# A change to a kernel

A Trainium2 kernel in raw Bass. Each change is traced through the code before it is run; then its result is given, and at the end why.

## The inputs

From the reference program:

~~~python
D_MODEL = 2048
BATCH = 1
SEQ = 256
DEPTH = 2
CHUNK = 64
EXPAND = 2
D_INNER = EXPAND * D_MODEL
HEAD_DIM = 128
N_HEADS = D_INNER // HEAD_DIM
N_LEFT_CHUNKS = 8
BAND = (N_LEFT_CHUNKS + 1) * CHUNK
REL_CLIP = 256
N_REL = 2 * REL_CLIP + 1
Q_BLOCK = 128
N_A_LAYERS = DEPTH // 2
N_B_LAYERS = DEPTH - N_A_LAYERS
EPS = 1e-6
NEG_INF = -1e30
N_META = 16
D_MIX = D_MODEL
CONV_W = D_MIX // 4
CONV_K = 31
HEAD_DIM_2 = 64
N_HEADS_2 = (D_MIX // 2) // HEAD_DIM_2
N_KV = 4
GROUP = N_HEADS_2 // N_KV
ATT_W = N_HEADS_2 * HEAD_DIM_2
KV_W = N_KV * HEAD_DIM_2
WINDOW = 128
BLOCK = 128
ROT_DIM = HEAD_DIM_2 // 4
ROPE_THETA = 500000.0
LRU_W = D_MIX // 4
LRU_HEADS = 8
LRU_HEAD_DIM = LRU_W // LRU_HEADS
LRU_CONV_K = 4
LRU_C = 8.0
IN_WIDTHS = (CONV_W, CONV_W, CONV_W,
             ATT_W, KV_W, KV_W, ATT_W,
             LRU_W, LRU_W)
IN_TOTAL = sum(IN_WIDTHS)
OUT_IN = CONV_W + ATT_W + LRU_W
LN_EPS = 1e-5
DEEPNORM_ALPHA = (2.0 * DEPTH) ** 0.25
NEG_INF_2 = -1e30
def setup_inputs(seed=0):
    out = dict(first_inputs(seed))
    for name, value in second_inputs(seed + 1).items():
        if name != "x":
            out[name + "_2"] = value
    return out
def setup_inputs(seed=0):
    import zlib
    import numpy as np
    out = dict(_drawn_inputs(seed))
    spreads = {}
    factors = {'a_norm': 8.0,
     'a_rel_bias': 8.0,
     'kv_norm': 8.0,
     'f_w': 2.912,
     'b_norm': 8.0,
     'final_norm': 2.888,
     'ln_in_g_2': 2.863,
     'conv_dw_b_2': 8.0,
     'conv_ln_g_2': 52.633,
     'conv_ln_b_2': 52.553,
     'conv_pw_b_2': 38.531,
     'attn_sinks_2': 48.367,
     'lru_conv_b_2': 8.0,
     'lru_ba_2': 200.0,
     'lru_bx_2': 64.0,
     'ln_in_b_2': 4.008}
    for name, (base, spread) in spreads.items():
        noise = np.random.default_rng([zlib.crc32(name.encode()), seed]).standard_normal(out[name].shape)
        drawn = base * np.exp(spread * noise) if base else spread * noise
        out[name] = __import__('jax').numpy.asarray(drawn.astype(out[name].dtype))
    for name, factor in factors.items():
        out[name] = (out[name] * factor).astype(out[name].dtype)
    return out
~~~

## The kernel

This version passes the check below. Parts that the changes do not touch are left out, as marked.

~~~python
from contextlib import ExitStack
import concourse.bass as bass
from concourse import mybir
import itertools
import numpy as np
F32 = mybir.dt.float32
F32R = mybir.dt.float32r
ALU = mybir.AluOpType
ACT = mybir.ActivationFunctionType
AX_X = mybir.AxisListType.X
P = 128
D = 2048
KT = D // P
S = 256
META = 16
T = S + META
# ... lines 17 to 35 left out
DEPTH = 2
HD = 64
HEADS_2 = 16
PAIRS_2 = HEADS_2 // 2
KV_HEADS = 4
ROT = 16
TAPS = 31
CT = 4
# ... lines 44 to 50 left out
U_K, U_V, U_Q, U_PAIR, U_CGATE = 4, 5, 6, 10, 18
N_LRU, N_PW, LAYER_PIECES = 67, 84, 115
O_OUT, LAYER_OUTPUTS = 20, 28
# ... lines 54 to 71 left out
def shape_constants():
    q = np.arange(P)[:, None]
    k = np.arange(P)[None, :]
    parts = {}
    parts["ident"] = (q == k).astype(np.float32)
    parts["ones"] = np.ones((P, P), np.float32)
    parts["tri"] = (q <= k).astype(np.float32)
    head = np.arange(P) % 2
    parts["twice"] = (q == np.arange(4 * META)[None, :] // 2).astype(np.float32)
    parts["head_of"] = np.stack([(head == e).astype(np.float32) for e in range(2)], 1)
    chunked = np.where(k < (q // CHUNK + 1) * CHUNK, 0.0, NEG).astype(np.float32)
    causal = np.where(k <= q, 0.0, NEG).astype(np.float32)
    seen = np.zeros((P, P), np.float32)
    parts["mask_a"] = np.concatenate([chunked, seen, chunked], 1)
    parts["mask_b"] = np.concatenate([causal, seen, causal], 1)
    meta = np.zeros((P, META), np.float32)
    window = np.where(k > q, 0.0, NEG).astype(np.float32)
    parts["mask_2"] = -np.concatenate([meta, causal, meta, window, causal], 1)
    half = ROT // 2
# ... lines 91 to 115 stand in the diff
        columns += a.shape[1]
    return at, np.concatenate(list(parts.values()), 1)
class Region:
    def __init__(self, tensor):
        self.tensor, self.at = tensor, 0
    def take(self, *shape):
        n = int(np.prod(shape))
        flat = self.tensor[:, self.at:self.at + n]
        self.at += n
        assert self.at <= self.tensor.shape[1], self.at
        if len(shape) == 1:
            return flat
        names = "abc"[:len(shape)]
        sizes = {x: s for x, s in zip(names, shape)}
        return flat.rearrange(f"p ({' '.join(names)}) -> p {' '.join(names)}", **sizes)
class Steps:
    def __init__(self, engine, sem):
        self.engine, self.sem, self.base, self.done = engine, sem, 0, 0
# ... lines 134 to 142 left out
def build_program(nc, io, const_at):
    with ExitStack() as ctx:
        def sb(name, shape, dt=F32):
            return ctx.enter_context(nc.sbuf_tensor(name, shape, dt))
        def sem(name):
            return ctx.enter_context(nc.semaphore(name))
# ... lines 149 to 153 left out
        scratch = sb("scratch", [P, 18680])
        consts = sb("consts", [P, 2 * P])
        gains = sb("gains", [P, len(VECTORS) * KT])
        proj = ctx.enter_context(nc.psum_tensor("proj", [P, 4, 512], F32))
        ps_s = ctx.enter_context(nc.psum_tensor("ps_s", [P, 2, 512], F32))
        ps_t = ctx.enter_context(nc.psum_tensor("ps_t", [P, 2, 512], F32))
# ... lines 160 to 171 left out
        part = one.take(2, S)
# ... lines 173 to 188 left out
        before = p_t.rearrange("p a b -> p (a b)")
# ... lines 190 to 198 left out
        two = Region(scratch)
        slots = two.take(28, T)
        val, glu, a_gates = slots[:, 0:4, :], slots[:, 4:8, :], slots[:, 0:8, :]
        c_gates = slots[:, 0:4, :]
        att = slots[:, 8:16, :]
        k_spread = slots[:, 16:20, :]
        lru_r, r_gates = slots[:, 20:24, :], slots[:, 24:28, :]
        lru_t = slots[:, 16:20, :]
        r_pad = two.take(CT, T + 3)
        c_pad = two.take(CT, T + TAPS - 1)
        lru_i, lru_a = r_pad[:, :, 3:3 + T], c_pad[:, :, TAPS - 1:TAPS - 1 + T]
        v_all = two.take(2, KV_HEADS * HD)
        ptm = two.take(T)
# ... lines 212 to 219 stand in the diff
        temp0 = two.at
        s2 = two.take(146 + T, 2)
        pt2 = two.take(2, 384)
        sm_even = two.take(META + 1, 2)
        turn_t = two.take(2, T)
        v_turned_meta = turn_t.rearrange("p a b -> p (a b)")[:, 0:KV_HEADS * HD]
        rc = two.take(CT, T)
        c_mu, c_mean, c_rstd = turn_t[:, 0, :], turn_t[:, 1, :], turn_t[:, 0, :]
        spare = Region(scratch)
        spare.at = temp0
        k_raw = spare.take(2, T)
        v_raw = spare.take(2, T)
        spare.at = temp0
        tanh_2 = [rc, spare.take(CT, T)]
        two.at = max(one.at, two.at)
# ... lines 235 to 261 left out
        def token_rows(first, count):
            return x_res[:, first:first + count, META:T].rearrange("p k (t f) -> p t k f", t=2)
        sides = [operand[:, n * SIDE:(n + 1) * SIDE].rearrange("p (k n) -> p k n", n=RAW_T) for n in range(4)]
        raws = [sides[2 * l:2 * l + 2] for l in range(2)]
        norms = [sides[2 - 2 * l:4 - 2 * l] for l in range(2)]
# ... lines 267 to 272 stand in the diff
        pieces_used = sem("pieces_used")
        half_copied = sem("half_copied")
        proj_free = sem("proj_free")
# ... lines 276 to 332 left out
        consts_2_in = sem("consts_2_in")
# ... lines 334 to 353 left out
        glu_fixed = sem("glu_fixed")
        glu_tanh = sem("glu_tanh")
        val_fixed = sem("val_fixed")
        val_ready = sem("val_ready")
        kv_fixed = sem("kv_fixed")
# ... lines 359 to 371 stand in the diff
        neg_max_ready = sem("neg_max_ready")
        exp_2_done = sem("exp_2_done")
# ... lines 374 to 391 left out
        gate_used = sem("gate_used")
# ... lines 393 to 436 left out
        def _(sp):
# ... lines 438 to 449 left out
            for dst, name in ((tri, "tri"), (masks["A"], "mask_a"), (masks["B"], "mask_b")):
                at, n = const_at[name]
                sp.dma_start(dst, c[:, at:at + n]).then_inc(consts_in, 16)
# ... lines 453 to 475 left out
            for phase in phases:
# ... lines 477 to 479 left out
                load_pair(phase, 0, False, first=phase == "B")
# ... lines 481 to 483 left out
                with sp.Fori(0, OUT_N) as j:
                    for half in range(2):
                        load_unit(UNIT0[phase] + UNITS_ATT + 2 * j + half, w_out_of[phase], half * D, j * UNIT_N)
            sp.wait_ge(og_split, 16)
            sp.dma_start(meta_in, io["meta_tokens_2"]).then_inc(meta_landed, 16)
            for l in range(DEPTH):
# ... lines 490 to 497 stand in the diff
            def load_piece(src):
                p = next(next_piece)
# ... lines 500 to 502 left out
            def rows_of(w, chunk, column):
                rows = w[chunk * PK * P:(chunk + 1) * PK * P, column:column + UNIT_N]
                return rows.rearrange("(k p) n -> p k n", p=P)
            for l in range(DEPTH):
                w_in, w_out = io["w_in_2"][l], io["w_out_2"][l]
                for unit, column in enumerate(UNIT_COLUMNS):
                    for chunk in range(PIECES):
                        if unit == 16 and chunk == 3:
# ... lines 511 to 520 left out
                for j in range(2, OUT_N):
                    if l + 1 == DEPTH and j == 4:
                        sp.wait_ge(y_split, 7 * DEPTH)
                        for n, dst in ((0, gain_row), (1, shift_row)):
                            row = io["layer_rows"][l, n * KT:(n + 1) * KT, :].rearrange("(a r) p -> a (r p)", a=1)
                            sp.dma_start(dst, row.to_broadcast([P, D])).then_inc(final_rows_in, 16)
# ... lines 527 to 536 left out
        def _(pool):
            pool.wait_ge(consts_in, 16 * 5)
            for phase in phases:
                if phase == "B":
                    pool.wait_ge(cum_copied, 1)
                with pool.Fori(0, PAIRS) as i:
# ... lines 543 to 553 left out
                    else:
                        for t, cols, keys in ((0, slice(0, P), P), (1, slice(P, 384), S)):
                            m = pool.tensor_tensor(bias[:, :, cols], bias_raw[:, :, 0:keys],
                                                   cum_pair[:, t, :].unsqueeze(2).to_broadcast([P, 2, keys]), ALU.add)
                        m.then_inc(decay_ready, 1)
                        pool.wait_ge(decay_ready, i + 1)
                        m = pool.tensor_tensor(bias, bias, mask.unsqueeze(1).to_broadcast([P, 2, 384]), ALU.add)
                    m.then_inc(bias_ready, 1)
# ... lines 562 to 567 stand in the diff
                pool.tensor_tensor(lru_i, lru_i, rc, ALU.mult).then_inc(lru_ix, 1)
                pool.wait_ge(gate_used, 5 * l + 3)
# ... lines 570 to 575 stand in the diff
            act.sem_inc(o_2_taken, 1)
            def split_hi(unit, s):
                piece = unit * PIECES + s
# ... lines 579 to 581 left out
            def copy_half(last_unit, output, bank):
                act.wait_ge(pieces_used, PIECES * (last_unit + 2))
                act.wait_ge(proj_free, output + 2)
                act.activation(part, proj[:, 2 * bank:2 * bank + 2, S:512], ACT.Copy).then_inc(half_copied, 1)
            def scale_half_values(last_unit, bank):
                act.wait_ge(pieces_used, PIECES * (last_unit + 2))
                for t in range(2):
                    m = act.activation(part[:, t, :], proj[:, 2 * bank + t, S:512], ACT.Copy, scale=rstd_column[:, t:t + 1])
# ... lines 590 to 632 left out
            def pair(phase, i, last, first=False):
# ... lines 634 to 666 left out
                act.activation(p_t, ps_t[:, :, 0:384], ACT.Copy).then_inc(pt_ready, 1)
# ... lines 668 to 679 left out
            def raw_his(l, pairs):
                dst = raws[l][0]
# ... lines 682 to 688 left out
            for phase in phases:
                r = phases.index(phase)
                if phase == "B":
# ... lines 692 to 700 left out
                    act.activation(gate_t, gate_u, ACT.Exp, scale=-1.0).then_inc(gate_exp, 1)
# ... lines 702 to 750 left out
            def hi(count):
                for _ in range(count):
                    p = next(next_hi)
                    s = p % PIECES
                    act.wait_ge(raw_landed[s], 16 * (p // PIECES) + 16)
                    act.wait_ge(pieces_used, p + 1)
                    act.activation(w_hi[:, s], w_raw[:, s], ACT.Copy).then_inc(hi_ready, 1)
            for l in range(DEPTH):
                p0 = PIECE_2 + LAYER_PIECES * l
                o0 = OUTPUT_2 + LAYER_OUTPUTS * l
# ... lines 761 to 768 left out
                def take(unit, dst, scale=1.0, sides=None, cols=slice(0, T)):
                    output = o0 + unit
                    act.wait_ge(pieces_used, p0 + last_piece(unit) + 1 + PIECES)
                    act.wait_ge(proj_free, output + 2)
                    banks = proj[:, 2 * (output % 2):2 * (output % 2) + 2, :]
                    m = act.activation(dst[:, :, cols], banks[:, :, cols], ACT.Copy, scale=scale)
                    if sides is not None:
                        m = act.activation(sides, banks[:, :, T:RAW_T], ACT.Copy, scale=scale)
                    m.then_inc(proj_free, 1)
                def take_raw(unit):
                    dst = k_raw if unit == U_K else v_raw if unit == U_V else slots[:, 2 * unit:2 * unit + 2, :]
# ... lines 780 to 796 left out
                act.activation(ln_mu, ps_s[:, 0, 0:T], ACT.Copy, scale=1.0 / D).then_inc(ln_mu_ready, 1)
# ... lines 798 to 810 left out
                if l == 0:
                    act.wait_ge(rows_landed, 16 * 3 * DEPTH)
                    act.wait_ge(exp_lam_in, 1)
                    act.activation(small[:, 1], small[:, 0], ACT.Exp, scale=-1.0).then_inc(exp_lam, 1)
# ... lines 815 to 835 left out
                act.wait_ge(glu_fixed, l + 1)
# ... lines 837 to 840 left out
                def shift_kv(which, dst):
                    act.wait_ge(kv_fixed, 2 * l + which + 1)
# ... lines 843 to 849 stand in the diff
                hi(1)
                in_hi_of(3)
# ... lines 852 to 858 left out
                for t in range(CT):
                    b = VEC["conv_dw_b"] + t
# ... lines 861 to 874 stand in the diff
                                       scale=-1.0)
                    if l + 1 < DEPTH:
                        m = act.activation(sms[i % 2][0:META, META, :], sinks[0:META, l, head:head + 2], ACT.Copy, scale=-1.0)
                    m.then_inc(sinks_in, 1)
                def exponentials(i):
# ... lines 880 to 882 left out
                    for h in range(2):
                        act.activation(s2[:, 0:145, h], s2[:, 0:145, h], ACT.Exp, bias=neg_max[:, 0, h:h + 1], scale=-1.0,
                                       accum_out=sums_2[:, 0, h:h + 1])
                        m = act.activation(s2[:, 145:418, h], s2[:, 145:418, h], ACT.Exp, bias=neg_max[:, 1, h:h + 1], scale=-1.0,
                                           accum_out=sums_2[:, 1, h:h + 1])
                        if l + 1 < DEPTH:
                            m = act.activation(sm[0:META, :, h], sm[0:META, :, h], ACT.Exp, bias=neg_max[0:META, 2, h:h + 1],
                                               scale=-1.0, accum_out=sums_2[0:META, 2, h:h + 1])
# ... lines 891 to 901 left out
                def copy_turned(i):
# ... lines 903 to 907 left out
                    act.activation(pt2, ps_t[:, :, 0:384], ACT.Copy).then_inc(pt2_ready, 1)
# ... lines 909 to 914 left out
                def copy_head_outputs(i):
                    act.wait_ge(o_2_done, PAIRS_2 * l + i + 1)
                    act.activation(att[:, i, live], ps_t[:, 0, live], ACT.Copy).then_inc(o_2_taken, 1)
                def take_recurrent(t):
# ... lines 919 to 922 left out
                    banks = (ps_s, proj[:, 2 * ((o0 + 17) % 2):2 * ((o0 + 17) % 2) + 2], ps_t, ps_s)[t]
                    for n, dst in ((0, lru_r), (1, lru_i)):
                        column = VEC[("lru_ba", "lru_bx")[n]] + t
                        m = act.activation(dst[:, t, :], banks[:, n, 0:T], ACT.Identity, bias=vec[:, column:column + 1])
                    m.then_inc(lru_taken, 1)
                def hi_of(src, rows, cols=live):
                    act.activation(y_hi[:, rows, cols], src[:, :, cols], ACT.Copy).then_inc(y_hi_ready, 1)
                def gate_tanhs(count, src):
                    if count < 4:
                        act.wait_ge(proj_free, o0 + U_PAIR + 1 + 2 * count + 3)
                    if count > 2:
                        act.wait_ge(gate_used, 5 * l + count - 1 - (count > 3))
                    act.activation(gate_tanh_of[count - 1][:, :, live], src[:, :, live], ACT.Tanh).then_inc(gate_tanh, 1)
                act.wait_ge(v_turned, l + 1)
                set_sinks(0)
                for i in range(PAIRS_2):
                    unit = U_PAIR + i
                    hi(1)
                    if i >= 1:
                        copy_turned(i - 1)
                    if i == 7:
                        act.wait_ge(c_summed, l + 1)
                        act.activation(c_mu[:, live], conv_sums, ACT.Copy, scale=1.0 / CONV_D).then_inc(c_mu_ready, 1)
                    if i >= 1:
                        copy_turned_meta(i - 1)
                    if i == 2:
                        act.wait_ge(proj_free, o0 + U_PAIR + 1 + 3)
                        w = VEC["lru_conv_w"]
                        for t in range(CT):
                            b = VEC["lru_conv_b"] + t
                            m = act.activation(rc[:, t, :], r_pad[:, t, 0:T], ACT.Identity, scale=vec[:, w + t:w + t + 1],
# ... lines 954 to 966 left out
                    elif i >= 1:
# ... lines 968 to 971 left out
                    if i == 5:
                        act.wait_ge(rc_tap, 4 * l + 4)
                        hi_of(rc, slice(8, 12), slice(0, T))
                    hi(1)
# ... lines 976 to 981 stand in the diff
                    if i == 7:
                        act.wait_ge(lru_c_ready, 1)
                        act.wait_ge(lru_gates, l + 1)
                        act.wait_ge(scores_2_done, PAIRS_2 * l + 8)
                        for t in range(CT):
                            m = act.activation(lru_t[:, t, :], lru_r[:, t, :], ACT.Tanh, scale=lru_c8[:, 0, l, t:t + 1])
                        m.then_inc(lru_tanh, 1)
                        act.wait_ge(c_sq_summed, l + 1)
                        for t in range(CT):
                            m = act.activation(lru_a[:, t, :], lru_r[:, t, :], ACT.Exp, scale=lru_c8[:, 1, l, t:t + 1])
                        m.then_inc(lru_exp, 1)
                        act.wait_ge(lru_ix, l + 1)
                        gate_tanhs(2, a_gates[:, 0:4, :])
                    hi(1)
                    if i < 2:
# ... lines 997 to 1005 stand in the diff
                hi(1)
                copy_turned(7)
                copy_turned_meta(7)
                gate_tanhs(3, a_gates[:, 4:8, :])
# ... lines 1010 to 1015 left out
                hi_of(att[:, 0:4, :], slice(0, 4))
# ... lines 1017 to 1035 left out
                act.wait_ge(gate_used, 5 * l + 4)
                hi_of(conv, slice(12, 16))
                hi(3)
                act.wait_ge(proj_free, o0 + U_CGATE + 1 + 3)
# ... lines 1040 to 1043 left out
                for half in range(2):
                    act.wait_ge(pieces_used, p0 + N_PW + half + 1 + PIECES)
                    banks = (ps_t, ps_s)[half]
# ... lines 1047 to 1052 left out
                for half in range(2):
                    act.wait_ge(y_ready, 4 * l + 3 + half)
# ... lines 1055 to 1060 left out
                def chunk_stats(j):
                    z = token_rows(2 * j, 2)
                    act.wait_ge(proj_free, o0 + O_OUT + j + 3)
# ... lines 1064 to 1074 left out
                for j in range(OUT_N):
# ... lines 1076 to 1079 left out
                    if l + 1 < DEPTH:
                        act.wait_ge(proj_free, o0 + O_OUT + j + 3)
# ... lines 1082 to 1089 left out
            def last_chunk_stats(t):
# ... lines 1091 to 1093 left out
                act.wait_ge(proj_free, o0 + O_OUT + j + 3 + t)
# ... lines 1095 to 1107 left out
        def _(pe):
            pe.sem_inc(pieces_used, PIECES)
            def multiply(unit, bank, rhs, first=True, last=True, chunk_wait=None):
                for s in range(PIECES):
# ... lines 1112 to 1114 left out
                    for kk in range(PK):
                        k = s * PK + kk
                        for t in range(2):
                            cols = slice(t * P, (t + 1) * P)
# ... lines 1119 to 1162 left out
            def pair(phase, i, last, first=False):
# ... lines 1164 to 1174 left out
                multiply(unit + 1, 1, other, chunk_wait=first_wait if first else None)
# ... lines 1176 to 1238 left out
            for phase in phases:
# ... lines 1240 to 1255 left out
                def halves(j, bank, peeled=False, meta=False):
# ... lines 1257 to 1267 left out
                    multiply(unit + 1, bank, gated[:, KT:2 * KT], first=False, chunk_wait=wait)
# ... lines 1269 to 1293 left out
            for l in range(DEPTH):
                o0 = OUTPUT_2 + LAYER_OUTPUTS * l
                raw, norm, y = raws[l], norms[l], ys[l]
                live = slice(0 if l + 1 < DEPTH else META, T)
                conv_sums = proj[:, 2 * ((o0 + U_PAIR + 6) % 2) + 1, live]
                def pieces(output, operand_2, chunks, cols=live, halfway=None, counted=True):
                    bank = 2 * ((o0 + output) % 2)
                    for chunk in chunks:
                        if chunk == 0:
                            pe.wait_ge(proj_free, o0 + output + 1)
                        multiply_piece(proj[:, bank:bank + 2], operand_2, chunk, chunk == 0, chunk == PIECES - 1, cols, halfway,
                                       counted)
# ... lines 1306 to 1317 left out
                for chunk in range(PIECES):
                    pe.wait_ge(raw_split, OUT_N * l + 2 * chunk + 2)
                    pieces(0, raw, (chunk,), slice(0, RAW_T))
                    if chunk == 1:
                        mean_sums()
                pieces(1, raw, (0, 1, 2, 3), slice(0, RAW_T))
                pieces(2, raw, (0, 1, 2), slice(0, RAW_T))
                square_sums()
                pieces(2, raw, (3,), slice(0, RAW_T))
# ... lines 1327 to 1344 stand in the diff
                        for r in range(2):
                            m = pe.transpose(ps_t[:, r, t * P:(t + 1) * P], v_raw[:, t, META + r * P:META + (r + 1) * P], ident)
                    m.then_inc(v_turned, 1)
                def double_meta_values():
# ... lines 1349 to 1386 stand in the diff
                    k = [k_spread[HD * h:HD * h + HD, i // 2, :] for h in range(2)]
                    for h in range(2):
# ... lines 1389 to 1407 left out
                def turn_meta_probabilities(i):
# ... lines 1409 to 1411 left out
                    pe.wait_ge(proj_free, o0 + output + 3)
# ... lines 1413 to 1428 left out
                def recurrent_gates():
                    pe.wait_ge(y_split, 7 * l + 1)
                    pe.wait_ge(neg_max_ready, PAIRS_2 * l + 7)
                    pe.wait_ge(proj_free, o0 + 17 + 1)
                    s = next_split()
                    other = 2 * ((o0 + 17) % 2)
                    for t in range(CT):
                        banks = (ps_s, proj[:, other:other + 2], ps_t, ps_s)[t]
                        if t == 2:
                            pe.wait_ge(o_2_taken, PAIRS_2 * l + 7)
                        if t == 3:
                            pieces(U_PAIR + 6, norm, (3,), counted=False)
                            pe.wait_ge(lru_taken, CT * l + 1)
                        for side in range(2):
                            m = products(banks[:, side, 0:T], s, t, slice(side * P, (side + 1) * P),
# ... lines 1444 to 1447 left out
                for i in range(PAIRS_2):
                    unit = U_PAIR + i
                    cols = live if i >= 2 else slice(0, T)
                    if i == 7:
# ... lines 1452 to 1458 stand in the diff
                    turn_probabilities(i - 1)
                    score(i)
                    if i == 7:
                        pe.wait_ge(conv_tap, TAPS * (l + 1))
                        pe.wait_ge(proj_free, o0 + unit - 1 + 3)
# ... lines 1464 to 1466 left out
                    pieces(unit, norm, (1,), cols, halfway=lambda: turn_meta_probabilities(i - 1))
                    head_values(i - 1)
                    pieces(unit, norm, (2,), cols)
# ... lines 1470 to 1485 left out
                def token_pieces(output, groups):
                    bank = 2 * ((o0 + output) % 2)
                    for group in groups:
                        if group == 0:
                            pe.wait_ge(proj_free, o0 + output + 1)
# ... lines 1491 to 1547 left out
                if l + 1 == DEPTH:
                    output = O_OUT + OUT_N - 1
                    bank = 2 * ((o0 + output) % 2)
                    pe.wait_ge(proj_free, o0 + output + 1)
                    parts = []
# ... lines 1553 to 1572 left out
        def _(dve):
# ... lines 1574 to 1581 left out
            def take_output(output, bank, dst):
                dve.wait_ge(half_copied, output + 1)
                dve.tensor_tensor(dst, proj[:, 2 * bank:2 * bank + 2, 0:S], part, ALU.add).then_inc(proj_free, 1)
# ... lines 1585 to 1614 left out
            def h_los(first, vector, dst, pairs):
                for pair_of_tiles in pairs:
                    dve.wait_ge(h_hi, first + pair_of_tiles + 1)
# ... lines 1618 to 1643 left out
            def gated_lo(r, c):
                dve.wait_ge(og_hi, 8 * r + c + 1)
                chunk = slice(4 * c, 4 * c + 4)
# ... lines 1647 to 1706 left out
            def copy_meta_and_rows():
# ... lines 1708 to 1718 left out
                dve.tensor_copy(tap_columns.rearrange("p l n -> p (l n)"), ps_t[:, 0, 0:DEPTH * CONV_ROWS]).then_inc(rows_copied, 1)
# ... lines 1720 to 1851 left out
            def over(row, n):
                return row.unsqueeze(1).to_broadcast([P, n, row.shape[-1]])
# ... lines 1854 to 1861 left out
            for l in range(DEPTH):
                p0 = PIECE_2 + LAYER_PIECES * l
                o0 = OUTPUT_2 + LAYER_OUTPUTS * l
# ... lines 1865 to 1867 left out
                def centre(c):
# ... lines 1869 to 1875 left out
                    else:
                        chunk = x_res[:, 4 * c:4 * c + 4, :]
# ... lines 1878 to 1884 left out
                def scale(c):
                    chunk = x_res[:, 4 * c:4 * c + 4, :]
                    dve.tensor_tensor(chunk, chunk, over(ln_rstd, 4), ALU.mult).then_inc(ln_scaled, 1)
# ... lines 1888 to 1962 left out
                dve.wait_ge(proj_free, o0 + 3 + 3)
                fix(glu, 2, glu_fixed)
# ... lines 1965 to 1967 left out
                dve.wait_ge(proj_free, o0 + U_K + 3)
                fix(k_raw, U_K, kv_fixed)
                lo(1)
                scale(3)
                lo(1)
# ... lines 1973 to 1988 stand in the diff
                    for r in range(2):
                        dve.tensor_copy(v_all[:, r, :], ps_t[:, r, 0:2 * P]).then_inc(v_all_ready, 1)
                def spread_meta_values():
                    dve.wait_ge(v_meta_doubled, l + 1)
                    doubled = ps_s[0:2 * META, 1, 0:2 * P].rearrange("p (k d) -> p k d", d=HD)
                    for e in range(2):
# ... lines 1995 to 2011 stand in the diff
                        dve.wait_ge(conv_tap, TAPS * l + tap)
                        for t in range(CT):
# ... lines 2014 to 2018 left out
                lo(1)
                dve.wait_ge(glu_tanh, l + 1)
                dve.wait_ge(val_ready, l + 1)
# ... lines 2022 to 2034 stand in the diff
                lo(1)
                copy_values()
                lo(1)
# ... lines 2038 to 2050 stand in the diff
                    n = PAIRS_2 * l + i
                    dve.wait_ge(scores_2_done, n + 1)
                    by_head = s2.rearrange("p c h -> p h c")
                    meta_by_head = sms[i % 2][0:META].rearrange("p c h -> p h c")
                    dve.tensor_tensor(by_head[:, :, 0:144], mask_2[:, 0:144].unsqueeze(1).to_broadcast([P, 2, 144]),
                                      ps_s[:, :, 0:144], ALU.subtract)
                    m = dve.tensor_tensor(by_head[:, :, 146:418], mask_2[:, 144:416].unsqueeze(1).to_broadcast([P, 2, T]),
                                          ps_s[:, :, 144:416], ALU.subtract)
                    if l + 1 < DEPTH:
                        m = dve.tensor_tensor(meta_by_head[:, :, 0:META],
                                              mask_2[0:META, META:2 * META].unsqueeze(1).to_broadcast([META, 2, META]),
# ... lines 2062 to 2069 left out
                def recurrent_taps(tap):
                    w = VEC["lru_conv_w"] + CT * tap
                    dve.wait_ge(rc_tap, 4 * l + tap)
                    for t in range(CT):
                        m = dve.scalar_tensor_tensor(rc[:, t, :], r_pad[:, t, tap:tap + T], vec[:, w + t:w + t + 1], rc[:, t, :],
                                                     ALU.mult, ALU.add)
                    m.then_inc(rc_tap, 1)
                def y_lo_of(count, src, rows, cols=live):
                    dve.wait_ge(y_hi_ready, 7 * l + count)
                    return dve.tensor_tensor(y_lo[:, rows, cols], src[:, :, cols], y_hi[:, rows, cols].bitcast(F32), ALU.subtract)\
                              .then_inc(y_split, 1)
                conv_sums = proj[:, 2 * ((o0 + U_PAIR + 6) % 2) + 1, live]
                def silu_of(count, dst, half):
                    dve.wait_ge(gate_tanh, 5 * l + count)
                    dve.scalar_tensor_tensor(dst[:, :, live], gate_tanh_of[count - 1][:, :, live], 1.0, half[:, :, live], ALU.add, ALU.mult).then_inc(gate_used, 1)
                    dve.wait_ge(gate_used, 5 * l + count)
# ... lines 2086 to 2092 stand in the diff
                    taps_now = TAPS_DURING[3 + i]
                    add_taps(min(1, taps_now))
                    if i == 7:
                        dve.wait_ge(c_mu_ready, l + 1)
                        dve.tensor_tensor(conv[:, :, live], conv[:, :, live], over(c_mu[:, live], CT), ALU.subtract).then_inc(c_centred, 1)
# ... lines 2098 to 2121 left out
                    if i == 7:
                        silu_of(2, a_gates[:, 0:4, :], a_gates[:, 0:4, :])
                        dve.tensor_tensor(att[:, 0:4, live], att[:, 0:4, live], a_gates[:, 0:4, live], ALU.mult).then_inc(y_ready, 1)
# ... lines 2125 to 2135 left out
                dve.tensor_tensor(conv[:, :, live], conv[:, :, live], over(c_rstd[:, live], CT), ALU.mult).then_inc(c_scaled, 1)
# ... lines 2137 to 2158 left out
                for half in range(2):
                    rows = slice(2 * half, 2 * half + 2)
                    dve.wait_ge(pw_taken, 2 * l + half + 1)
# ... lines 2162 to 2196 left out
                for j in range(OUT_N):
# ... lines 2198 to 2203 left out
                    else:
# ... lines 2205 to 2208 left out
                        if j == 5:
                            dve.memset(shift_lhs[0:2], 1.0).then_inc(shift_lhs_ready, 1)
                            dve.wait_ge(final_rows_in, 16 * 3)
                            dve.wait_ge(proj_free, o0 + O_OUT + j + 3)
# ... lines 2213 to 2215 left out
                        if j == 6:
                            dve.wait_ge(proj_free, o0 + O_OUT + j + 3)
# ... lines 2218 to 2222 left out
            def last_rows(t):
# ... lines 2224 to 2226 left out
                dve.wait_ge(proj_free, o0 + O_OUT + last + 2)
# ... lines 2228 to 2230 left out
                dve.wait_ge(proj_free, o0 + O_OUT + last + 3 + t)
# ... lines 2232 to 2291 left out
def layout(inputs):
# ... lines 2293 to 2298 left out
    for g, name in enumerate(("lru_wa_2", "lru_wx_2")):
        w = inputs[name]
        for e in range(2):
            rows, cols = slice(64 * e, 64 * e + 64), slice(P * g + 64 * e, P * g + 64 * e + 64)
# ... lines 2303 to 2318 left out
~~~

## The check

Each version is built for the chip and then run in the instruction-level simulator with its race detector on. The run must end, and the outputs must be finite and agree with the reference within bounds. A version can fail by a data race, a semaphore race, a deadlock, NaN or inf, wrong values, a read of memory that it has not written, or a refusal by the build. The simulator fills memory that was never written with NaN and refuses most reads of bytes that still belong to an earlier tile.

## Change 1, to the kernel above

~~~diff
--- before.py
+++ after.py
@@ -91,25 +91,11 @@
     inv = (np.float32(500000.0) ** (-np.arange(half, dtype=np.float32) / np.float32(half))).astype(np.float32)
     angle = np.arange(T, dtype=np.float32)[None, :] * inv[:, None]
     cos, sin = np.ones((P, T), np.float32), np.zeros((P, T), np.float32)
-    partner = np.zeros(HD, int)
     for d in range(ROT):
-        partner[d] = d + half if d < half else d - half
         for e in range(2):
             cos[HD * e + d] = np.cos(angle[d % half])
             sin[HD * e + d] = np.sin(angle[d % half]) * (-1.0 if d < half else 1.0)
     parts["cos"], parts["sin"] = cos, sin
-    perm = np.zeros((P, P), np.float32)
-    spread = np.zeros((2, 2, P, P), np.float32)
-    for m in range(P):
-        d = m % HD
-        if d < ROT:
-            perm[HD * (m // HD) + partner[d], m] = 1.0
-        for e in range(2):
-            spread[e, 0, HD * e + d, m] = 1.0
-            if d < ROT:
-                spread[e, 1, HD * e + partner[d], m] = 1.0
-    parts["perm"] = perm
-    parts["spread"] = spread.reshape(4, P, P).transpose(1, 0, 2).reshape(P, 4 * P)
     at, columns = {}, 0
     for name, a in parts.items():
         at[name] = (columns, a.shape[1])
@@ -212,8 +198,6 @@
         two.at = 10752
         mask_2 = two.take(2 * META + 3 * P)
         cos, sin = two.take(T), two.take(T)
-        perm = two.take(P)
-        spread = two.take(4, P)
         twice, head_of = two.take(4 * META), two.take(2)
         conv = two.take(CT, T)
         v_meta = two.take(KV_HEADS, P)
@@ -267,6 +251,7 @@
         ys = raws
         gate_tanh_of = [a_gates[:, 4:8, :], tanh_2[0], tanh_2[0], tanh_2[1], tanh_2[0]]
         conv_squares = lru_a
+        partners = [rc[:, 0:2, :], rc[:, 2:4, :]]
         raw_landed = [sem(f"raw_landed_{s}") for s in range(PIECES)]
         hi_ready = sem("hi_ready")
         pieces_split = sem("pieces_split")
@@ -359,13 +344,12 @@
         kv_ready = sem("kv_ready")
         pads_ready = sem("pads_ready")
         conv_in = sem("conv_in")
-        kv_turned = sem("kv_turned")
-        k_spread_ready = sem("k_spread_ready")
+        partners_landed = [sem(f"partners_landed_{n}") for n in range(2)]
+        k_spread_landed = sem("k_spread_landed")
         v_turned = sem("v_turned")
         v_all_ready = sem("v_all_ready")
         v_meta_copied = sem("v_meta_copied")
         v_meta_doubled = sem("v_meta_doubled")
-        q_turned = sem("q_turned")
         q_rotated = sem("q_rotated")
         sinks_in = sem("sinks_in")
         scores_2_done = sem("scores_2_done")
@@ -490,8 +474,7 @@
                 sp.dma_start(rows_in[0:VEC_ROWS, 0, l, :], io["layer_rows"][l]).then_inc(rows_landed, 16)
                 sp.dma_start(rows_in[0:CONV_ROWS, 1, l, :], io["conv_rows"][l]).then_inc(rows_landed, 16)
                 sp.dma_start(sinks[:, l, :], io["attn_sinks_2"][l:l + 1, :].to_broadcast([P, HEADS_2])).then_inc(rows_landed, 16)
-            for dst, name in ((mask_2, "mask_2"), (cos, "cos"), (sin, "sin"), (perm, "perm"), (twice, "twice"),
-                              (head_of, "head_of"), (spread.rearrange("p a b -> p (a b)"), "spread")):
+            for dst, name in ((mask_2, "mask_2"), (cos, "cos"), (sin, "sin"), (twice, "twice"), (head_of, "head_of")):
                 at, n = const_at[name]
                 sp.dma_start(dst, io["shape_constants"][:, at:at + n]).then_inc(consts_2_in, 16)
             next_piece = itertools.count(PIECE_2)
@@ -562,6 +545,8 @@
             pool.wait_ge(sumsq_ready, 24)
             pool.memset(r_pad[:, :, 0:3], 0.0)
             pool.memset(c_pad[:, :, 0:TAPS - 1], 0.0).then_inc(pads_ready, 1)
+            pool.wait_ge(glu_fixed, 1)
+            pool.memset(rc, 0.0).then_inc(pads_ready, 1)
             for l in range(DEPTH):
                 pool.wait_ge(lru_gates, l + 1)
                 pool.wait_ge(rc_tap, 4 * l + 4)
@@ -570,6 +555,9 @@
                 pool.wait_ge(o_2_taken, PAIRS_2 * l + 9)
                 live = slice(0 if l + 1 < DEPTH else META, T)
                 pool.tensor_tensor(att[:, 4:8, live], att[:, 4:8, live], a_gates[:, 4:8, live], ALU.mult).then_inc(y_ready_pool, 1)
+                if l + 1 < DEPTH:
+                    pool.wait_ge(gate_used, 5 * l + 5)
+                    pool.memset(rc, 0.0).then_inc(pads_ready, 1)
         @block.scalar
         def _(act):
             act.sem_inc(s_added, 1)
@@ -843,7 +831,21 @@
                     for t in range(2):
                         m = act.activation(dst[:, t, :], dst[:, t, :], ACT.Identity, bias=raw_sides[:, U_K + which, t, 1:2])
                     m.then_inc(kv_ready, 1)
+                def fetch_partners(n, tile):
+                    half = ROT // 2
+                    for first in (0, HD):
+                        for to, of in ((first, first + half), (first + half, first)):
+                            act.dma_start(partners[n % 2][to:to + half], tile[of:of + half]).then_inc(partners_landed[n % 2], 16)
+                def spread_keys():
+                    act.wait_ge(q_rotated, 5 * l + 1)
+                    for h in range(2):
+                        for e in range(2):
+                            act.dma_start(k_spread[HD * h:HD * h + HD, e::2, :], k_raw[HD * e:HD * e + HD])\
+                               .then_inc(k_spread_landed, 16)
                 shift_kv(0, k_raw)
+                act.wait_ge(kv_ready, 2 * l + 1)
+                act.wait_ge(pads_ready, l + 2)
+                fetch_partners(0, k_raw)
                 hi(1)
                 affine(3)
                 take_raw(5)
@@ -861,14 +863,24 @@
                     m = act.activation(conv[:, t, live], c_pad[:, t, live], ACT.Identity, scale=tap_columns[:, l, t:t + 1],
                                        bias=vec[:, b:b + 1])
                 m.then_inc(conv_tap, 1)
-                take(U_Q, att[:, 0:2, :], cols=live)
+                def take_queries(j):
+                    take(U_Q + j, att[:, 2 * j:2 * j + 2, :], cols=live)
+                    act.wait_ge(proj_free, o0 + U_Q + j + 3)
+                    if j == 1:
+                        act.wait_ge(q_rotated, 5 * l + 1)
+                    if j >= 2:
+                        act.wait_ge(q_rotated, 5 * l + j)
+                    fetch_partners(j + 1, att[:, 2 * j:2 * j + 2, :])
+                take_queries(0)
                 hi(1)
                 shift_kv(1, v_raw)
-                hi(3)
-                take(U_Q + 1, att[:, 2:4, :], cols=live)
+                hi(2)
+                spread_keys()
+                hi(1)
+                take_queries(1)
                 for j in range(2, 4):
                     hi(4)
-                    take(U_Q + j, att[:, 2 * j:2 * j + 2, :], cols=live)
+                    take_queries(j)
                 def set_sinks(i):
                     head = 2 * i
                     m = act.activation(s2[:, 144:146, :], sinks[:, l, head:head + 2].unsqueeze(1).to_broadcast([P, 2, 2]), ACT.Copy,
@@ -976,6 +988,8 @@
                     if i == 6:
                         take_recurrent(3)
                         hi(1)
+                        act.wait_ge(gate_used, 5 * l + 1)
+                        take(unit, a_gates[:, 4:6, :], 0.5, cols=live)
                         act.wait_ge(lru_taken, 4 * l + 4)
                         act.activation(lru_r, lru_r, ACT.Sigmoid)
                         act.activation(lru_i, lru_i, ACT.Sigmoid).then_inc(lru_gates, 1)
@@ -997,9 +1011,7 @@
                         take(unit, r_pad[:, 2 * i:2 * i + 2, 3:3 + T])
                     elif i < 4:
                         take(unit, r_gates[:, 2 * i - 4:2 * i - 2, :], 0.5, cols=live)
-                    else:
-                        if i == 6:
-                            act.wait_ge(gate_used, 5 * l + 1)
+                    elif i != 6:
                         take(unit, a_gates[:, 2 * i - 8:2 * i - 6, :], 0.5, cols=live)
                     if i == 4:
                         gate_tanhs(1, r_gates)
@@ -1327,18 +1339,8 @@
                 for unit in range(3, RAW_UNITS):
                     pieces(unit, raw, (0, 1, 2, 3), slice(0, RAW_T))
                 if l == 0:
-                    pe.wait_ge(consts_2_in, 16 * 7)
-                def spread_keys(r):
-                    pe.wait_ge(kv_ready, 2 * l + 1)
-                    if r == 1:
-                        pe.wait_ge(k_spread_ready, KV_HEADS * l + 2)
-                    for e, banks in ((0, ps_s), (1, ps_t)):
-                        for turned_side in range(2):
-                            m = pe.matmul(banks[:, turned_side, 0:T], spread[:, 2 * e + turned_side, :], k_raw[:, r, :],
-                                          start=True, stop=True)
-                        m.then_inc(kv_turned, 1)
+                    pe.wait_ge(consts_2_in, 16 * 5)
                 def turn_values():
-                    pe.wait_ge(k_spread_ready, KV_HEADS * l + 4)
                     pe.wait_ge(kv_ready, 2 * l + 2)
                     for t in range(2):
                         pe.transpose(ps_s[0:META, 0, t * P:(t + 1) * P], v_raw[:, t, 0:META], ident)
@@ -1349,38 +1351,20 @@
                     pe.wait_ge(v_meta_copied, l + 1)
                     pe.matmul(ps_s[0:4 * META, 1, 0:KV_HEADS * HD], twice[0:META, :], v_turned_meta[0:META, :], start=True, stop=True)\
                       .then_inc(v_meta_doubled, 1)
-                def exchange_queries(r, banks):
-                    pe.wait_ge(proj_free, o0 + U_Q + r + 3)
-                    if r == 0:
-                        pe.wait_ge(v_all_ready, 3 * l + 3)
-                    if r >= 2:
-                        pe.wait_ge(q_rotated, 4 * l + r - 1)
-                    for e in range(2):
-                        m = pe.matmul(banks[:, e, live], perm, att[:, 2 * r + e, live], start=True, stop=True)
-                    m.then_inc(q_turned, 1)
                 for chunk in range(PIECES):
                     pe.wait_ge(in_split, 4 * l + chunk + 1)
                     pieces(U_Q, norm, (chunk,))
-                    if chunk == 1:
-                        spread_keys(0)
-                pieces(U_Q + 1, norm, (0, 1))
-                spread_keys(1)
-                pieces(U_Q + 1, norm, (2, 3))
+                pieces(U_Q + 1, norm, (0, 1, 2, 3))
                 pieces(U_Q + 2, norm, (0,))
                 turn_values()
                 pieces(U_Q + 2, norm, (1,))
                 double_meta_values()
-                pieces(U_Q + 2, norm, (2,))
-                exchange_queries(0, ps_s)
-                pieces(U_Q + 2, norm, (3,))
-                pieces(U_Q + 3, norm, (0,))
-                exchange_queries(1, ps_t)
-                pieces(U_Q + 3, norm, (1, 2))
-                exchange_queries(2, ps_s)
-                pieces(U_Q + 3, norm, (3,))
+                pieces(U_Q + 2, norm, (2, 3))
+                pieces(U_Q + 3, norm, (0, 1, 2, 3))
                 def score(i):
-                    pe.wait_ge(q_rotated, 4 * l + (3 if i == 0 else 4))
-                    pe.wait_ge(k_spread_ready, KV_HEADS * l + KV_HEADS)
+                    pe.wait_ge(q_rotated, 5 * l + i // 2 + 2)
+                    pe.wait_ge(k_spread_landed, 16 * 4 * (l + 1))
+                    pe.wait_ge(v_all_ready, 3 * l + 3)
                     if i == 7:
                         pe.wait_ge(lru_taken, CT * l + 4)
                     q = [att[HD * h:HD * h + HD, i, :] for h in range(2)]
@@ -1452,7 +1436,6 @@
                         pe.wait_ge(lru_taken, CT * l + 2)
                     pieces(unit, norm, (0,), cols)
                     if i == 0:
-                        exchange_queries(3, ps_t)
                         score(0)
                         pieces(unit, norm, (1, 2, 3), cols)
                         continue
@@ -1973,16 +1956,12 @@
                 fix(val, 0, val_fixed)
                 lo(2)
                 in_lo_of(3)
-                def rotate_keys(r):
-                    for e, banks in ((0, ps_s), (1, ps_t)):
-                        kv = 2 * r + e
-                        dve.wait_ge(kv_turned, 4 * l + kv + 1)
-                        if kv:
-                            dve.wait_ge(k_spread_ready, 4 * l + kv)
-                        dve.tensor_tensor(k_spread[:, kv, :], banks[:, 0, 0:T], cos, ALU.mult)
-                        step(dve.tensor_tensor(turn_t[:, 0, :], banks[:, 1, 0:T], sin, ALU.mult))
-                        dve.tensor_tensor(k_spread[:, kv, :], k_spread[:, kv, :], turn_t[:, 0, :], ALU.add)\
-                           .then_inc(k_spread_ready, 1)
+                def rotate(n, tile, scale, cols):
+                    part = partners[n % 2][:, :, cols]
+                    dve.wait_ge(partners_landed[n % 2], 16 * 4 * ((3, 2)[n % 2] * l + n // 2 + 1))
+                    dve.scalar_tensor_tensor(tile, tile, scale, over(cos[:, cols], 2), ALU.mult, ALU.mult)
+                    step(dve.scalar_tensor_tensor(part, part, scale, over(sin[:, cols], 2), ALU.mult, ALU.mult))
+                    dve.tensor_tensor(tile, tile, part, ALU.add).then_inc(q_rotated, 1)
                 def copy_values():
                     dve.wait_ge(v_turned, l + 1)
                     dve.tensor_copy(v_turned_meta[0:META], ps_s[0:META, 0, 0:2 * P]).then_inc(v_meta_copied, 1)
@@ -1995,17 +1974,8 @@
                         m = dve.tensor_scalar(v_meta[0:2 * META, :, HD * e:HD * e + HD], doubled, head_of[0:2 * META, e:e + 1],
                                               None, ALU.mult)
                     m.then_inc(v_all_ready, 1)
-                def rotate_queries(r, banks):
-                    dve.wait_ge(q_turned, 4 * l + r + 1)
-                    if r:
-                        dve.wait_ge(q_rotated, 4 * l + r)
-                    else:
-                        dve.wait_ge(k_spread_ready, KV_HEADS * l + KV_HEADS)
-                    q = att[:, 2 * r:2 * r + 2, live]
-                    dve.scalar_tensor_tensor(q, q, HD ** -0.5, over(cos[:, live], 2), ALU.mult, ALU.mult)
-                    step(dve.scalar_tensor_tensor(turn_t[:, :, live], banks[:, :, live], HD ** -0.5, over(sin[:, live], 2),
-                                                  ALU.mult, ALU.mult))
-                    dve.tensor_tensor(q, q, turn_t[:, :, live], ALU.add).then_inc(q_rotated, 1)
+                def rotate_queries(r):
+                    rotate(r + 1, att[:, 2 * r:2 * r + 2, live], HD ** -0.5, live)
                 taps_done = [1]
                 def add_taps(count):
                     for tap in range(taps_done[0], taps_done[0] + count):
@@ -2022,13 +1992,12 @@
                 dve.wait_ge(pads_ready, 1)
                 dve.scalar_tensor_tensor(c_pad[:, :, TAPS - 1:TAPS - 1 + T], glu, 1.0, val, ALU.add, ALU.mult).then_inc(conv_in, 1)
                 if l == 0:
-                    dve.wait_ge(consts_2_in, 16 * 7)
-                rotate_keys(0)
+                    dve.wait_ge(consts_2_in, 16 * 5)
                 lo(1)
                 dve.wait_ge(proj_free, o0 + U_V + 3)
                 fix(v_raw, U_V, kv_fixed)
                 lo(2)
-                rotate_keys(1)
+                rotate(0, k_raw, 1.0, slice(0, T))
                 add_taps(1)
                 lo(2)
                 add_taps(1)
@@ -2038,13 +2007,13 @@
                 spread_meta_values()
                 add_taps(TAPS_DURING[0] - 2)
                 lo(1)
-                rotate_queries(0, ps_s)
+                rotate_queries(0)
                 lo(1)
                 add_taps(TAPS_DURING[1])
                 lo(1)
-                rotate_queries(1, ps_t)
+                rotate_queries(1)
                 lo(2)
-                rotate_queries(2, ps_s)
+                rotate_queries(2)
                 lo(1)
                 add_taps(TAPS_DURING[2])
                 def score_maxima(i):
@@ -2086,7 +2055,7 @@
                 for i in range(PAIRS_2):
                     if i == 0:
                         lo(1)
-                        rotate_queries(3, ps_t)
+                        rotate_queries(3)
                     score_maxima(i)
                     if i >= 1:
                         lo(1)
~~~

### Trace

1. Hunks in order.
- Constants lose `perm` and `spread`. `two` loses the same tiles.
- `partners` is added as two halves of `rc`.
- Semaphores `kv_turned`, `k_spread_ready` and `q_turned` give way to `partners_landed[0..1]` and `k_spread_landed`.
- `consts_2_in` drops from 7 loads to 5.
- Pool zeroes `rc`, once in layer 0 and again at the layer change, counting `pads_ready`.
- Act gains `fetch_partners`, `spread_keys` (DMA from `k_raw` to `k_spread`) and `take_queries`.
- The take of unit 16 moves before the sigmoids at i == 6.
- PE loses the spread and exchange matmuls, and `score` gets new waits.
- DVE gets one `rotate` on SBUF operands, five `q_rotated` counts per layer.

2. Constants: the new tuple holds mask_2, cos, sin, twice and head_of, which is 5 DMAs. Both waits say `16 * 5`. This agrees.

3. `partners_landed`: per layer n = 0, 2, 4 use semaphore 0 and n = 1, 3 use semaphore 1, with four DMAs of 16 each.
- The wait is `16*4*((3,2)[n%2]*l + n//2 + 1)`. For l=0, n=4 it is 192, three fetches. For l=1, n=0 it is 256, the fourth. For l=1, n=3 it is 64*4, the fourth on semaphore 1.
- Can a later fetch fill an earlier count? Fetch 2 waits `q_rotated` 5l+1, fetch 3 waits 5l+2 and fetch 4 waits 5l+3. Each comes after the rotation that consumed the same half, so two fetches never share a semaphore in flight. The same waits protect the buffer half from being overwritten.

4. Are all partner bytes written? A fetch fills partitions 0..15 and 64..79. The rest come from `pool.memset(rc, 0.0)`, and fetch 0 waits `pads_ready, l + 2`. In layer 0 that is 2, the pads memset and the rc memset. In layer 1 it is 3, after `gate_used` 5, the last reader of `tanh_2[0]`, which is `rc`. The sine is zero on the other rows, so they stay zero. In layer 1 the fetch also copies att columns 0..15, which were written earlier, and `rotate` with `live` ignores them.

5. DMA shapes: `partners[..][to:to+8]` is [8,2,272], as is the source. `k_spread[HD*h:.., e::2, :]` is [64,2,272], from `k_raw[HD*e:..]`. Slot 2r+e gets head e of tile r in both halves, as the old matmuls did. Partitions come from dim 0 only. Each SBUF pair in `rotate` starts at partition 0.

6. Act overwrites `rc` at i == 2 for the LRU conv. Is `rotate(4)` finished? DVE runs it before `score_maxima(0)`, and the pair 0 probabilities that act handles before i == 2 depend on those maxima. This looks ordered, with some of the waits left out.

7. `k_raw` is the new source of a late DMA. Who writes those bytes next?
- `spare.at = temp0; k_raw = spare.take(2, T)` covers temp0+0..543.
- `s2 = two.take(146 + T, 2)` starts at the same temp0 and covers 0..835.
- `set_sinks` writes `s2[:, 144:146, :]`, offsets 288..291, on all 128 partitions. In `k_raw` that is tile 1, columns 16..19, which every `spread_keys` DMA reads.

8. What orders that write after the DMAs? Act runs `spread_keys()` between `hi(2)` and `hi(1)`, then `take_queries(1)`, (2), (3), then `act.wait_ge(v_turned, l + 1)` and `set_sinks(0)`. Issue on act's queue does not mean completion. The Trainium skill's DMA page says the completion semaphore is the ordering a kernel author has.
- `k_spread_landed` is a new name, so every wait on it must be in the diff. The only one is in PE's `score`: `pe.wait_ge(k_spread_landed, 16 * 4 * (l + 1))`.
- `v_turned` comes from `turn_values`, which now waits only on `kv_ready`. Before the change the PE matmuls reading `k_raw` preceded it on PE, so `v_turned` covered them. That cover went with the removed block.

9. Could act depend on `score(0)` by another path before `set_sinks(0)`?
- `take_queries(3)` waits for the pieces of unit 9, `proj_free` from act's own take, and `q_rotated` 5l+3. DVE's rotations 0..3 wait for `partners_landed`, not for the spread.
- The `hi` calls wait for `pieces_used`. PE does unit 10 chunk 0, then `score(0)`, then chunks 1..3. A `hi` before `set_sinks(0)` would have to need chunk 1 of unit 10, a lead of six pieces. The same lead at i == 1 would make the `hi` before `copy_turned(0)` need chunk 2 of unit 11, which sits behind `head_values(0)`, and that needs the copied probabilities. The passing code would then hang, so the lead is smaller and there is no such path.

10. So act's write to `s2` and the four DMA reads of `k_raw` have no order between them, in both layers. Being early in practice would not help, since no semaphore chain carries the completion to act. By contrast, DVE's `score_maxima(0)` writes to `s2` wait for `scores_2_done`, which follows `score`, so those are safe.

11. Remaining places.
- The `k_raw` fetch reads at n = 0 are closed by `rotate`'s wait on `partners_landed[0]`.
- The moved take of unit 16 keeps its `gate_used, 5 * l + 1` wait, and PE's last piece of unit 16 precedes the `t == 3` gates that `take_recurrent(3)` already needs, so no cycle appears.
- PSUM `ps_s` for `score(0)` is protected by `v_all_ready, 3 * l + 3`, kept in `score`.
- `q_rotated` for `score(i)` is 5l + i//2 + 2: pair 0 needs 2, pair 7 needs 5, which match.
- Whether the `hi` and `lo` counts around `spread_keys` still interleave cannot be fully counted, as several lines are left out. Nothing printed shows a cycle.

12. Weighing: the one fault found is the unordered pair of act's `set_sinks(0)` write and the `spread_keys` DMA reads of `k_raw`, present on every schedule as a missing order. The forecast is a data race reported by the detector in layer 0.

Verdict before the run: it fails with a data race (chance of passing: 8 in 100).

### Result

The version failed with a data race.

~~~text
RaceCondition: Single-core race (core 0)
WRITE(scratch) without proper synchronization with prior op READ(scratch) that updates k_spread_landed to 48, but this WRITE only waited on k_spread_landed >= 0. The prior op is SDMA packets on HWDGE queue of Activation (qActDynamicHW) engines 0,1,2,3,4,5,6,7,8,9,10,11,12,13,14,15 (#12 on engine 0).
Prior Instruction I-2651 : ACT DMACopy out=[dt.float32@scratch_set+1199872:[[18680, 64], [544, 2], [1, 272]]] in=[dt.float32@scratch_set+13378:[[18680, 64], [272, 2], [1, 272]]] queue=qActDynamicHW mode=Copy oob_is_err=True cce_op=AluOpType.bypass single_packet=False ant_dge_precooked=False  update:S[k_spread_landed]+=16
Current Instruction I-2708 : ACT Activation wait:S[v_turned]>=1 out=[dt.float32@scratch_set+13666:[[18680, 128], [1, 4]]] in=[dt.float32@scratch_set+17140:[[18680, 128], [0, 2], [1, 2]], 0, -1, 0] func=ActivationFunctionType.Copy 
~~~

## Trying a fix

Step 8 found it: set_sinks(0) writes scratch 13666..13669, which is k_raw at 13378 plus 288. The prior read is the h=1, e=0 spread DMA that brings k_spread_landed to 48. Act must wait for the full 64 per layer before that write.

~~~diff
--- before.py
+++ after.py
@@ -947,4 +947,5 @@
                     act.activation(gate_tanh_of[count - 1][:, :, live], src[:, :, live], ACT.Tanh).then_inc(gate_tanh, 1)
                 act.wait_ge(v_turned, l + 1)
+                act.wait_ge(k_spread_landed, 16 * 4 * (l + 1))
                 set_sinks(0)
                 for i in range(PAIRS_2):
~~~

Four DMAs of 16 make 64 per layer, so the new wait covers every k_raw read before s2 reuses the bytes. They were issued earlier on act and depend on nothing after the wait, so no cycle arises. Layer 1 issues follow layer 0's wait in program order. What remains is a hidden fault after layer 0's first pair, such as the rc reuse or the moved take of unit 16, whose neighbouring lines are partly left out. Chance of passing: 82 in 100.

The patched version passed the check.

The run confirms that the order closes the race and that both layers complete with values in bounds; no chip run was made of the patched version. The patch cures the fault: the wait stands directly before act's first write over `k_raw`. It keeps the DMA spread, and gives up only act's freedom to pass this point before the four DMAs have landed. No other printed place needs the same wait.

## Why change 1 failed

The deciding rule, from the Trainium skill's DMA page, is that a wait for the full completion count orders a DMA against later work; being issued earlier on act's queue does not order these reads before act's write. Before the change PE's spread matmuls read `k_raw` ahead of `turn_values`, so act's wait for `v_turned` covered them.

A chip is exposed too: a late DMA would copy sink values into `k_spread` as keys. How often that would happen is not run.

The trace in hindsight. Steps 7, 8 and 10 decided it. The write that the message reports waits for `v_turned` >= 1, and the count of 48 lies below the 64 of one layer, so the race is in layer 0, as forecast. Recounted and found to hold: `s2` spans 836 elements; the `partners_landed` waits of 192, 256 and 256; `pads_ready` 2 and 3; `q_rotated` 2 and 5 for pairs 0 and 7.

Step 6 rested on left-out waits, and the lead of six pieces in step 9 assumes four `hi` calls per unit, partly unprinted. The pass of the patched version settles in the simulator the doubts on `rc`, the moved take and the `hi` and `lo` counts. The same race in layer 1 was not shown by itself, since the failing run stopped in layer 0.

To carry over. When matmuls that read a buffer are replaced by DMAs, find each later writer of the aliased bytes (here `s2` over `k_raw`) and check that the write is ordered after the DMAs' full completion count, either by a wait of its own engine or through another engine that has waited for that count. A semaphore of the old reading engine does not by itself cover the reads; it does if that engine waits for the count, or for a signal of another engine that has waited for that count, before it signals.
